# A change to a kernel

A Trainium2 kernel in raw Bass. Each change is traced through the code before it is run; then its result is given, and at the end why.

## The inputs

From the reference program:

~~~python
D_MODEL = 1024
BATCH = 1
SEQ = 512
DEPTH = 2
DEC_BATCH = 8
DEC_SEQ = 8
PAST_LEN = 1024
PAGE_SIZE = 128
N_META = 16
N_BRANCH = 4
BRANCH_W = 256
D_FF = 2816
CONV_C = 256
CONV_K = 31
RET_HEADS = 4
RET_DK = 64
RET_DV = 64
GLA_HEADS = 4
GLA_DK = 32
GLA_DV = 64
GLA_RANK = 16
GLA_TAU = 16.0
DIFF_HEADS = 4
DIFF_HD = 32
DIFF_VD = 2 * DIFF_HD
REL_BUCKETS = 32
REL_MAX_DIST = 128
CHUNK = 128
Q_BLOCK = 128
ROPE_BASE = 10000.0
EPS = 1e-6
IN_SIZES = (CONV_C, CONV_C,
            RET_HEADS * RET_DK, RET_HEADS * RET_DK, RET_HEADS * RET_DV, RET_HEADS * RET_DV,
            GLA_HEADS * GLA_DK, GLA_HEADS * GLA_DK, GLA_HEADS * GLA_DV, GLA_HEADS * GLA_DV, GLA_RANK,
            DIFF_HEADS * 2 * DIFF_HD, DIFF_HEADS * 2 * DIFF_HD, DIFF_HEADS * DIFF_VD,
            N_BRANCH * D_MODEL)
N_IN = sum(IN_SIZES)
kernel_name = "hybrid_gated_branch_decoder_step"
~~~

The reference program's inputs, by name, type and shape:

~~~text
x_prompt: float32 [1, 512, 1024]
x_sample: float32 [8, 8, 1024]
cache_k: float32 [2, 80, 128, 4, 64]
cache_v: float32 [2, 80, 128, 4, 64]
page_table: int32 [8, 8]
state_ret: float32 [2, 8, 4, 64, 64]
state_gla: float32 [2, 8, 4, 32, 64]
state_conv: float32 [2, 8, 30, 256]
meta_tokens: float32 [16, 1024]
rel_bias: float32 [32, 4]
norm_ffn1: float32 [2, 1024]
ffn1_gate: float32 [2, 1024, 2816]
ffn1_up: float32 [2, 1024, 2816]
ffn1_down: float32 [2, 2816, 1024]
norm_mix: float32 [2, 1024]
w_in: float32 [2, 1024, 7184]
b_in: float32 [2, 7184]
conv_w: float32 [2, 31, 256]
conv_b: float32 [2, 256]
conv_ln_g: float32 [2, 256]
conv_ln_b: float32 [2, 256]
ret_gn: float32 [2, 4, 64]
gla_alpha_w: float32 [2, 16, 128]
gla_alpha_b: float32 [2, 128]
gla_gn: float32 [2, 4, 64]
q_norm: float32 [2, 32]
k_norm: float32 [2, 32]
lam_q1: float32 [2, 32]
lam_k1: float32 [2, 32]
lam_q2: float32 [2, 32]
lam_k2: float32 [2, 32]
diff_subln: float32 [2, 64]
w_branch: float32 [2, 4, 256, 1024]
w_out: float32 [2, 1024, 1024]
norm_ffn2: float32 [2, 1024]
ffn2_gate: float32 [2, 1024, 2816]
ffn2_up: float32 [2, 1024, 2816]
ffn2_down: float32 [2, 2816, 1024]
~~~

## The kernel

This version passes the check below. Parts that the changes do not touch are left out, as marked.

~~~python
from contextlib import ExitStack
import math
import numpy as np
import concourse.bass as bass
from concourse import mybir
F32 = mybir.dt.float32
F32R = mybir.dt.float32r
U32 = mybir.dt.uint32
I32 = mybir.dt.int32
ALU = mybir.AluOpType
ACT = mybir.ActivationFunctionType
AX_X = mybir.AxisListType.X
ds = bass.ds
P = 128
D, FF, DEPTH = 1024, 2816, 2
KD, KF = D // P, FF // P
NB, NT = 8, 8
META, SEQ = 16, 512
TS = NB * NT
T = TS + META + SEQ
HALF = T // 2
LP = META + SEQ
PAST, PAGE = 1024, 128
PAGES = PAST // PAGE
POOL = NB * PAGES * 5 // 4
H = 4
# ... lines 27 to 31 left out
WINDOWS = 5
# ... lines 33 to 47 left out
DQ, DK, RQ, RK, GQ, GK, RG, GR, CG, CA = 0, 2, 4, 6, 8, 9, 10, 12, 14, 16
NZ = len(Z_COLS)
# ... lines 50 to 56 left out
P_CB, P_LG, P_LB = P_CW + 2 * CK, P_CW + 2 * CK + 2, P_CW + 2 * CK + 4
# ... lines 58 to 64 left out
REL = PAST + NT
RL = REL + 127
SKEW = P - 1 + LP
GAMMA = [1.0 - 2.0 ** (-5 - h) for h in range(H)]
LEVELS = (128, 64, 32, 16, 8, 4, 2)
def window(w):
    return (0, TS + META) if w == 0 else (TS + META + P * (w - 1), P)
level_items = [(n, w) for n in range(len(LEVELS) + 1) for w in range(WINDOWS)
               if w or n == 0 or LEVELS[n - 1] <= META]
def items_through(n):
    return sum(m <= n for m, _ in level_items)
def level_start(b):
    return 0 if b <= NT else TS if b <= META else TS + META
def split_cols(ap):
    return ap.rearrange("p (h t) -> p h t", h=2)
def build(nc, h_in, wstream, wlow, params, vbias, cache_k, cache_v, page_table, st_ret, st_gla,
# ... lines 81 to 84 left out
    skewed = nc.dram_tensor("bias_skewed", (P * (H * SKEW + 1),), F32).ap()
    gate_rows = nc.dram_tensor("gate_rows", (KD, P, EARLY, T), F32).ap()
    h_rows = nc.dram_tensor("h_rows", (P, STAGES, T), F32).ap()
    with ExitStack() as ctx:
# ... lines 89 to 112 left out
        ssum = keep("ssum", [P, 2 * NB * (CK - 1 + NT)])[:, 0:T]
# ... lines 114 to 119 left out
        pages = keep("pages", [1, NB * PAGES], I32)
        assert at <= nc.sbuf_usable_end, at
        TB = 4 * T
        Z = place("Z", [P, NZ, T], F32, arena)
        V = place("V", [P, WINDOWS, 768], F32, arena + NZ * TB)
        od = place("od", [P, 2, T], F32, arena + NZ * TB + 15360)
        work = arena + NZ * TB + 15360 + 2 * TB
        GL = V[96:112, 0, 0:T]
# ... lines 128 to 137 left out
        s_bias = area("s_bias", [P, PAST + NT], 32768)
        new_bias = area("new_bias", [P, 4, TS], 36896)
        new_mask = area("new_mask", [P, 4, TS], 37920)
        qbd = area("qbd", [P, 2, NB, 32], 38944)
# ... lines 142 to 145 left out
        s_half = area("s_half", [P, 2, 2 * NT], 49952)
        p_bias = area("p_bias", [P, H, LP], 0)
# ... lines 148 to 152 left out
        dec = area("dec", [P, H, P], 27264)
        dec0 = area("dec0", [P, H, 80], 29312)
        gq = area("gq", [P, 2, 208], 30592)
        gk = area("gk", [P, 2, 208], 32256)
        seqs = area("seqs", [P, NB], 33920)
        ss = area("ss", [P, 2, NB, P], 33984)
        vm = area("vm", [P, 2, NB, P], 42176)
        rqh = area("rqh", [P, 2, T], 0)
        rkh = area("rkh", [P, 2, T], 4736)
        rtmp = area("rtmp", [P, 2, 2, T], 9472)
        rkt = area("rkt", [P, WINDOWS, 2, P], 9472)
# ... lines 164 to 168 left out
        g_kt = area("g_kt", [P, WINDOWS, P], 9472)
        g_sc = area("g_sc", [P, WINDOWS, 512], 12032)
        g_vm = area("g_vm", [P, NB, 256], 22272)
# ... lines 172 to 174 left out
        g_ss = area("g_ss", [P, NB, 256], 39552)
        aw = area("aw", [P, P], 50368)
        g_seqs = area("g_seqs", [P, NB], 31488)
# ... lines 178 to 183 left out
        ue_s = place("ue_s", [P, 2, NB, CK - 1 + NT], F32, sum_room)
# ... lines 185 to 202 left out
        ps = ctx.enter_context(nc.psum_tensor("ps", [P, 8, 512], F32))
# ... lines 204 to 254 left out
        ret_tables_loaded = msem("ret_tables_loaded")
        rope_swapped, rope_turned, ret_scaled, ret_blocks, ret_keys, ret_scores, ret_decayed, ret_mixed, ret_evac, ret_update, ret_state = (
            msem(n) for n in ("rope_swapped", "rope_turned", "ret_scaled", "ret_blocks", "ret_keys", "ret_scores",
                              "ret_decayed", "ret_mixed", "ret_evac", "ret_update", "ret_state"))
        ret_spread, ret_s_update, ret_s_state = msem("ret_spread"), msem("ret_s_update"), msem("ret_s_state")
        decay_tables_loaded, gla_tables_loaded = msem("decay_tables_loaded"), msem("gla_tables_loaded")
        alpha_taken, masks_loaded = msem("alpha_taken"), msem("level_masks_loaded")
        alpha_product, alpha_log, gla_summed, gla_exp_b, gla_diff, gla_exp_last, gla_scaled, gla_blocks, gla_keys = (
            msem(n) for n in ("alpha_product", "alpha_log", "gla_summed", "gla_exp_b", "gla_diff", "gla_exp_last",
                              "gla_scaled", "gla_blocks", "gla_keys"))
        lvl_diff, lvl_exp, lvl_ready, lvl_scores, lvl_taken = (msem("level_" + n) for n in ("diff", "exp", "ready", "scores", "taken"))
        gla_mixed, gla_evac, gla_update, gla_state, gla_spread, gla_s_update, gla_s_state = (
# ... lines 267 to 290 left out
        POOL_LOADS = ((vb_loaded, 1), (low_loaded, 1), (attn_tables_loaded, 9), (prompt_bias_loaded, 1),
                      (ret_tables_loaded, 8), (decay_tables_loaded, 2), (masks_loaded, 2), (gla_tables_loaded, 2), (conv_loaded, 2),
# ... lines 293 to 371 left out
        def _(pl):
# ... lines 373 to 387 left out
            pl.dma_start(bass.AP(tensor=skewed.tensor, offset=skewed.offset, ap=[[H * SKEW + 1, P], [SKEW, H], [1, SKEW]]),
                         bass.AP(tensor=scratch.tensor, offset=scratch.offset + RL - SKEW, ap=[[0, P], [2 * RL, H], [1, SKEW]])
# ... lines 390 to 392 left out
            with pl.Fori(0, DEPTH) as l:
# ... lines 394 to 397 left out
                pl.dma_start(vb[:, :], vbias[ds(l, 1)].to_broadcast([P, 768])).then_inc(vb_loaded, 16)
# ... lines 399 to 405 left out
                for t in range(NT):
                    src = bass.AP(tensor=scratch.tensor, offset=scratch.offset + NT - 1 - t,
                                  ap=[[RL, 16], [1, PAST + NT]])
                    pl.dma_start(s_bias[t:P - NT + t + 1:NT, :], src).then_inc(attn_tables_loaded, 16)
# ... lines 410 to 412 left out
                pl.dma_start(v_out[ds(l, 1), 0:80, 0:1].rearrange("a p w n -> (a p) (w n)"), V[0:80, 0, 512:768]).then_inc(mixers_stored, 16)
                pl.dma_start(v_out[ds(l, 1), :, 1:WINDOWS].rearrange("a p w n -> (a p) w n"), V[:, 1:WINDOWS, 512:768]).then_inc(mixers_stored, 16)
# ... lines 415 to 419 left out
                for j in range(2):
                    pl.dma_start(convs_out[ds(l, 1), :, j:j + 1].rearrange("a p j b r -> (a p) (j b) r"),
                                 ue_s[:, j, :, NT:NT + CK - 1]).then_inc(mixers_stored, 16)
# ... lines 423 to 426 left out
                src = bass.AP(tensor=skewed.tensor, offset=skewed.offset + P - 1, ap=[[H * SKEW, P], [SKEW, H], [1, LP]])
                pl.dma_start(p_bias[:, :, :], src).then_inc(prompt_bias_loaded, 16)
                pl.wait_ge(sample_placed, 4)
                pl.dma_start(rope[:, :, :], c_rope).then_inc(ret_tables_loaded, 16)
                pl.dma_start(perm[:, :], c_perm).then_inc(ret_tables_loaded, 16)
                pl.dma_start(dec[:, :, :], c_dec).then_inc(ret_tables_loaded, 16)
                pl.dma_start(dec0[0:80, :, :], c_dec0).then_inc(ret_tables_loaded, 16)
                pl.dma_start(gq[:, :, :], c_gq).then_inc(ret_tables_loaded, 16)
                pl.dma_start(gk[:, :, :], c_gk).then_inc(ret_tables_loaded, 16)
                pl.dma_start(seqs[0:TS, :], c_seq).then_inc(ret_tables_loaded, 16)
                pl.dma_start(ss[:, :, :, :], st_ret[ds(l, 1)].rearrange("a p j b n -> (a p) j b n")).then_inc(ret_tables_loaded, 16)
                pl.dma_start(aw[96:112, :], params[ds(l, 1), 0:16, P_AW:P_AW + P].rearrange("a p n -> (a p) n")).then_inc(decay_tables_loaded, 16)
                pl.wait_ge(prompt_scores, WINDOWS * H)
# ... lines 440 to 443 left out
                pl.wait_ge(ret_state, WINDOWS)
                pl.dma_start(ret_out[ds(l, 1)].rearrange("a p j n -> (a p) j n"), rst[:, :, :]).then_inc(mixers_stored, 16)
                pl.wait_ge(ret_s_state, 1)
                pl.dma_start(rets_out[ds(l, 1)].rearrange("a p j b n -> (a p) j b n"), ss[:, :, :, :]).then_inc(mixers_stored, 16)
                pl.wait_ge(mixers_stored, 16 * (MIXER_STORES - 2))
                pl.dma_start(g_ss[:, :, :], st_gla[ds(l, 1)].rearrange("a p b n -> (a p) b n")).then_inc(gla_tables_loaded, 16)
                pl.dma_start(g_seqs[0:TS, :], c_seq).then_inc(gla_tables_loaded, 16)
                pl.wait_ge(gla_state, WINDOWS)
# ... lines 452 to 467 left out
        def _(act):
# ... lines 469 to 519 left out
            def link(ins):
                chain[0] += 1
                ins.then_inc(scalar_chain, 1)
# ... lines 523 to 540 left out
            def attention_sample(l):
# ... lines 542 to 555 left out
                for p in range(4):
# ... lines 557 to 566 left out
                    if p == 0:
# ... lines 568 to 570 left out
                        for j in range(2):
                            act.wait_ge(conv_loaded, 32)
                            act.wait_ge(conv_gated, j + 1)
                            act.activation(ue_s[:, j, :, CK - 1:CK - 1 + NT], glu[:, j, 0:TS].rearrange("p (b t) -> p b t", b=NB),
# ... lines 575 to 585 left out
            def prompt_steps():
                return [(j, h) for j in range(WINDOWS) for h in range(H)]
            def attention_prompt(l):
                def exps(x):
                    n = META if x < H else P
                    ns = META + P * (x // H)
# ... lines 592 to 619 left out
            def retention(l):
# ... lines 621 to 628 left out
                for w in range(WINDOWS):
                    n = window(w)[1]
                    act.wait_ge(ret_blocks, w + 1)
                    act.activation(rkt[0:n, w, :, :], ps[0:n, w % 2, 0:256].rearrange("p (j c) -> p j c", j=2), ACT.Copy).then_inc(ret_keys, 1)
# ... lines 633 to 645 left out
            def gla(l):
                for w in range(WINDOWS):
                    n = window(w)[1]
                    act.wait_ge(gla_blocks, w + 1)
                    act.activation(g_kt[0:n, w, :], ps[0:n, 4 + w % 2, 0:P], ACT.Copy).then_inc(gla_keys, 1)
# ... lines 651 to 668 left out
            def head_norms(l):
                gate_out(l, 20)
                act.wait_ge(lvl_scores, len(level_items))
# ... lines 672 to 754 left out
        def _(pe):
            def products(p, slot, blocks, k0, xh, xl, start=True, stop=True, wh=None, wl=None):
                wh = w_hi[:, slot, :, :] if wh is None else wh
                wl = w_lo[:, slot, :, :] if wl is None else wl
                for k in range(blocks[0], blocks[1]):
                    for n, (wp, xp) in enumerate(((wh, xh), (wl, xh), (wh, xl))):
                        for half in range(2):
                            mm = pe.matmul(ps[:, 2 * p + half, 0:HALF], wp[:, k, :],
                                           xp[:, k0 + k - blocks[0], half * HALF:(half + 1) * HALF],
# ... lines 764 to 768 left out
            def sum_tile(p, mat, tile, start=True, stop=True):
                for half in range(2):
                    mm = pe.matmul(ps[:, 2 * p + half, 0:HALF], mat, tile[:, half * HALF:(half + 1) * HALF], start=start, stop=stop)
# ... lines 772 to 869 left out
            def attention_sample(l):
# ... lines 871 to 883 left out
                for p in range(4):
# ... lines 885 to 913 left out
                    for r0 in (0, 64):
                        mm = pe.matmul(ps[r0:r0 + 64, 5, 0:256], s_turn[0:TS, 8, r0:r0 + 64], V[0:TS, 0, 512:768], start=False, stop=True)
# ... lines 916 to 920 left out
            def attention_prompt(l):
                steps = [(j, h) for j in range(WINDOWS) for h in range(H)]
# ... lines 923 to 937 left out
                def outputs(x):
# ... lines 939 to 944 left out
                    for s in range(j):
                        pe.matmul(out, V[:, s + 1, vc:vc + 64], p_turn[:, x % 2, s * P:(s + 1) * P], start=s == 0, stop=False)
                    pe.matmul(out, V[64:64 + META, 0, vc:vc + 64], p_meta[64:64 + META, x % 2, 0:n],
# ... lines 948 to 965 left out
                    if x:
                        outputs(x - 1)
                outputs(len(steps) - 1)
            def retention(l):
                pe.wait_ge(prompt_evac, 10)
                pe.wait_ge(decay_tables_loaded, 16 * 2)
                for half in range(2):
                    mm = pe.matmul(ps[:, 4 + half, 0:HALF], aw[96:112, :], GL[:, half * HALF:(half + 1) * HALF], start=True, stop=True)
                mm.then_inc(alpha_product, 1)
                pe.wait_ge(ret_tables_loaded, 16 * 8)
                for t in range(4):
                    if t >= 2:
                        pe.wait_ge(rope_turned, t - 1)
                    sum_tile(t % 2, perm[:, :], Z[:, RQ + t, :]).then_inc(rope_swapped, 1)
                early_gates(l, 8)
                pe.wait_ge(ret_scaled, 1)
                for w in range(WINDOWS):
                    c0, n = window(w)
                    if w >= 2:
                        pe.wait_ge(ret_keys, w - 1)
                    pe.transpose(ps[0:n, w % 2, 0:P], rkh[:, 0, c0:c0 + n], ident[:, :])
                    pe.transpose(ps[0:n, w % 2, P:2 * P], rkh[:, 1, c0:c0 + n], ident[:, :]).then_inc(ret_blocks, 1)
                def scores(w):
                    c0, n = window(w)
                    for h in range(H):
                        r0 = 64 * (h % 2)
                        mm = pe.matmul(ps[0:n, h % 2, h // 2 * n:(h // 2 + 1) * n], Z[r0:r0 + 64, RK + h // 2, c0:c0 + n],
                                       Z[r0:r0 + 64, RQ + h // 2, c0:c0 + n], start=True, stop=True)
                    mm.then_inc(ret_scores, 1)
                pe.wait_ge(ret_keys, WINDOWS)
                scores(0)
                for w in range(WINDOWS):
                    c0, n = window(w)
                    early_gates(l, 2)
                    pe.wait_ge(ret_decayed, w + 1)
                    if w + 1 < WINDOWS:
                        scores(w + 1)
                    if w == 0:
                        pe.wait_ge(alpha_taken, 1)
                    if w >= 2:
                        pe.wait_ge(ret_evac, w - 1)
                    if w:
                        pe.wait_ge(ret_state, w)
                    for j in range(2):
                        out = ps[:, 2 + w % 2, P * j:P * j + n]
                        for i in range(2):
                            h = 2 * j + i
                            pe.matmul(out[64 * i:64 * i + 64, :], V[0:n, w, 64 * h:64 * h + 64], rsc[0:n, w % 2, h * n:(h + 1) * n],
                                      start=True, stop=True)
                        if w:
# ... lines 1016 to 1023 stand in the diff
                        mm = pe.matmul(ps[:, 4 + w % 2, P * j:P * j + P], rkt[r0:r0 + rows, w, j, :], V[r0:r0 + rows, w, P * j:P * j + P],
                                       start=True, stop=True)
                    mm.then_inc(ret_update, 1)
# ... lines 1027 to 1036 stand in the diff
                for w in range(WINDOWS):
                    c0, n = window(w)
                    if w == 0:
                        pe.wait_ge(ret_evac, WINDOWS)
                    if w >= 2:
                        pe.wait_ge(gla_keys, w - 1)
                    pe.transpose(ps[0:n, 4 + w % 2, 0:P], g_kh[:, c0:c0 + n], ident[:, :]).then_inc(gla_blocks, 1)
                early_gates(l, 8)
                pe.wait_ge(ret_s_state, 1)
                for idx, (n, w) in enumerate(level_items):
                    c0, cols = window(w)
                    pe.wait_ge(lvl_ready, n + 1)
                    if idx:
                        pe.wait_ge(lvl_taken, idx)
                    if idx == 1:
                        pe.wait_ge(gla_keys, WINDOWS)
                    for h in range(H):
                        if n == 0:
                            k, q = Z[32 * h:32 * h + 32, GK, :], Z[32 * h:32 * h + 32, GQ, :]
                        else:
                            k, q = g_kl[32 * h:32 * h + 32, n % 2, :], g_ql[32 * h:32 * h + 32, n % 2, :]
                        mm = pe.matmul(ps[0:cols, h, 0:cols], k[:, c0:c0 + cols], q[:, c0:c0 + cols], start=True, stop=True)
                    mm.then_inc(lvl_scores, 1)
                    early_gates(l, 1)
                pe.wait_ge(lvl_taken, len(level_items))
                pe.wait_ge(gla_tables_loaded, 16 * 2)
                for w in range(WINDOWS):
                    c0, n = window(w)
                    if w >= 2:
                        pe.wait_ge(gla_evac, w - 1)
                    if w:
                        early_gates(l, 3 if w == 1 else 4)
                        pe.wait_ge(gla_state, w)
                    for j in range(2):
                        out = ps[:, w % 2, P * j:P * j + n]
                        for i in range(2):
                            h = 2 * j + i
                            pe.matmul(out[64 * i:64 * i + 64, :], V[0:n, w, 256 + 64 * h:320 + 64 * h], g_sc[0:n, w, h * n:(h + 1) * n],
                                      start=True, stop=True)
                        if w:
                            mm = pe.matmul(out, g_st[:, P * j:P * j + P], g_qh[:, c0:c0 + n], start=False, stop=True, skip_group_check=True)
                        else:
                            for b in range(NB):
                                mm = pe.matmul(out[:, NT * b:NT * b + NT], g_ss[:, b, P * j:P * j + P], g_qh[:, NT * b:NT * b + NT],
                                               start=False, stop=True, skip_group_check=True)
                    mm.then_inc(gla_mixed, 1)
                    r0, rows = (64, META) if w == 0 else (0, P)
                    pe.matmul(ps[:, 2 + w % 2, 0:256], g_kt[r0:r0 + rows, w, :], V[r0:r0 + rows, w, 256:512], start=True, stop=True).then_inc(gla_update, 1)
# ... lines 1085 to 1092 stand in the diff
                pe.wait_ge(gla_s_state, 1)
                pe.wait_ge(gla_evac, WINDOWS)
                pe.wait_ge(conv_done, 1)
                for j in range(2):
                    sum_tile(j, ones[:, 1, :], branch_tiles[2 + j]).then_inc(hn_summed, 1)
                for j in range(2):
                    mm = sum_tile(2, ones[:, 0, :], branch_tiles[j], start=j == 0, stop=j == 1)
                mm.then_inc(hn_summed, 1)
                for i, (banks, width, tiles) in enumerate(HEAD_NORMS):
                    pe.wait_ge(hn_squared, i + len(tiles))
                    if i < 3:
                        pe.wait_ge(hn_centered, (1, 2, 4)[i])
                    else:
                        pe.wait_ge(hn_log_ready, i - 2)
                    for n in range(len(tiles)):
                        mm = sum_tile(banks, ones[:, 0 if width == 256 else 1, :], hn_sq[:, (i + n) % 4, :], start=n == 0, stop=n == len(tiles) - 1)
                    mm.then_inc(hn_totalled, 1)
                    if i in (3, 6):
                        early_gates(l, 8)
            def gates(l):
                pe.wait_ge(hn_log_ready, 7)
                pe.sem_inc(phases_entered, 1)
                with pe.Fori(0, 2) as i:
                    for mm in range(4):
                        m = i * 4 + mm
                        quad, slot = l * QUADS + U_MERGE // RING + i * 2 + mm // 2, mm % 2 * 2
                        unit_ready(quad, slot)
                        pe.wait_ge(gate_tanh, m + KD * EARLY)
                        products(3, slot, (0, 8), 0, x_hi, x_lo).then_inc(units_multiplied, 1)
                        unit_ready(quad, slot + 1)
                        pe.wait_ge(br_split, 8)
                        for b in range(4):
                            if b in (0, 3):
                                pe.wait_ge(branch_taken, m * 4 + 4 + b // 3)
                            last = products(BRANCH_BANKS[b], slot + 1, (2 * b, 2 * b + 2), 2 * b, br_hi, br_lo)
                            last.then_inc(*((branch_products, 1) if b < 3 else (units_multiplied, 1)))
                pe.wait_ge(branch_taken, 4 * KD + 4)
                pe.drain().then_inc(mixers_left, 1)
            pe.sem_inc(units_multiplied, RING)
            pe.wait_ge(consts_loaded, 16 * CONSTS)
            pe.wait_ge(bias_row_made, 1)
            for n, c in enumerate(range(0, RL, 512)):
                mm = pe.matmul(ps[0:16, 4 + n, 0:min(512, RL - c)], rb[0:33, :], bucket[0:33, c:min(c + 512, RL)], start=True, stop=True)
            mm.then_inc(bias_row_made, 1)
            pe.wait_ge(bias_row_made, 3)
            with pe.Fori(0, DEPTH) as l:
                gate_up(l, 0, U_FFN1)
                residual(l, 0, U_DOWN1, DOWN_BLOCKS, hid_hi, hid_lo, l * 2 * KF)
                norm(l, 1)
                project(l)
                attention_sample(l)
# ... lines 1144 to 1152 left out
        def _(v):
# ... lines 1154 to 1224 left out
            def link(ins):
                chain[0] += 1
                ins.then_inc(vector_chain, 1)
                v.wait_ge(vector_chain, chain[0])
            def project(l):
# ... lines 1230 to 1232 left out
                for g in range(3):
                    for w in range(WINDOWS):
# ... lines 1235 to 1241 left out
                        v.tensor_tensor(V[0:n, w, 256 * g:256 * g + 256], ps[0:n, idx % 8, 0:256], vb[0:n, 256 * g:256 * g + 256], ALU.add).then_inc(v_ready, 1)
# ... lines 1243 to 1251 left out
            def attention_sample(l):
# ... lines 1253 to 1264 left out
                for j in range(2):
                    for g in range(4):
                        ins = v.tensor_copy(qbd[32 * g:32 * g + 32, j, :, 8 * g:8 * g + 8],
                                            Z[32 * g:32 * g + 32, DQ + j, 0:TS].rearrange("p (b t) -> p b t", b=NB))
                ins.then_inc(queries_placed, 1)
# ... lines 1270 to 1272 left out
                link(v.tensor_tensor(new_bias[:, :, :].rearrange("p a (b s) -> p a b s", s=NT),
                                     new_mask[:, :, :].rearrange("p a (b s) -> p a b s", s=NT),
                                     s_bias[:, None, None, PAST:PAST + NT].to_broadcast([P, 4, NB, NT]), ALU.add))
                part = early_taps // 9
                for p in range(4):
# ... lines 1278 to 1300 left out
                    for h2 in range(2):
                        for j in range(2):
# ... lines 1303 to 1305 left out
                            ins = v.tensor_tensor(od[64 * h2:64 * h2 + 64, j, 2 * NT * p:2 * NT * (p + 1)].rearrange("p (b t) -> p b t", b=2),
                                                  s_half[64 * h2:64 * h2 + 64, j, :].rearrange("p (b t) -> p b t", b=2), rows[:, :, c + 8:c + 16], ALU.add)
                    ins.then_inc(sample_placed, 1)
# ... lines 1309 to 1312 left out
            early_taps = len(taps) - steps_taps * WINDOWS * H
# ... lines 1314 to 1317 left out
                v.wait_ge(conv_gated, 2)
                v.memset(ue_p[:, :, 0:CK - 1], 0.0).then_inc(conv_gated, 1)
            def conv_taps(first, end):
                if first == 0:
                    v.wait_ge(conv_rows, 4)
                    v.wait_ge(conv_gated, 3)
                for n in range(first, end):
                    k, j, part = taps[n]
                    tap = prm[:, P_CW + CK * j + k:P_CW + CK * j + k + 1]
                    if part:
                        src = ue_p[:, j, k:k + LP]
                        dst = Z[:, CG + j, TS:T]
                    else:
                        src = ue_s[:, j, :, k:k + NT]
                        dst = Z[:, CG + j, 0:TS].rearrange("p (b t) -> p b t", b=NB)
                    if k == 0:
                        v.tensor_scalar(dst, src, tap, prm[:, P_CB + j:P_CB + j + 1], ALU.mult, ALU.add).then_inc(conv_steps, 1)
                    else:
                        v.wait_ge(conv_steps, n - 3)
                        v.scalar_tensor_tensor(dst, src, tap, dst, ALU.mult, ALU.add).then_inc(conv_steps, 1)
            def gate_low(l, f):
                split_low(l * QUADS + (U_GATES + f) // RING + 1, f % RING)
            def attention_prompt(l):
                steps = [(j, h) for j in range(WINDOWS) for h in range(H)]
                def biased(x):
                    j, h = steps[x]
                    n = META if j == 0 else P
                    ns = META + P * j
                    t0 = 0 if j == 0 else META + P * (j - 1)
                    v.wait_ge(prompt_scores, x + 1)
                    if x >= 2:
                        v.wait_ge(prompt_turned, x - 1)
                    for i in range(2):
                        src = ps[0:n, 2 * i:2 * i + 2, :].rearrange("p b c -> p (b c)")[:, 0:ns]
                        ins = v.tensor_tensor_reduce(out=p_prob[0:n, x % 2, i, 0:ns], in0=src, in1=p_bias[0:n, h, LP - P - t0:LP - P - t0 + ns],
                                                     scale=ATT_SCALE, scalar=-3e38, op0=ALU.add, op1=ALU.max, accum_out=small[0:n, x % 2, 4 + i:5 + i])
                    link(ins)
                    v.tensor_scalar(small[0:n, x % 2, 0:2], small[0:n, x % 2, 4:6], -1.0, None, ALU.mult).then_inc(prompt_max, 1)
                v.wait_ge(z_ready, NZ + 1)
                v.wait_ge(prompt_bias_loaded, 16)
                v.wait_ge(sample_turned, 4)
                biased(0)
                for x, (j, h) in enumerate(steps):
                    n = META if j == 0 else P
                    ns = META + P * j
                    v.wait_ge(prompt_exp, 2 * (x + 1))
                    sums = small[0:n, x % 2, 2:4]
                    link(v.reciprocal(sums, sums))
                    link(v.tensor_tensor(sums[:, 1:2], sums[:, 1:2], coef[0:n, 4:5], ALU.mult))
                    one, two = p_prob[0:n, x % 2, 0, 0:ns], p_prob[0:n, x % 2, 1, 0:ns]
                    link(v.tensor_scalar(one, one, sums[:, 0:1], None, ALU.mult))
# ... lines 1369 to 1374 stand in the diff
                v.wait_ge(conv_steps, len(taps))
                v.sem_inc(conv_done, 1)
            def by_window(ap, j=None):
                return ap[:, TS + META:T].rearrange("p (w t) -> p w t", t=P)
            def retention(l):
                v.wait_ge(ret_tables_loaded, 16 * 8)
                v.wait_ge(prompt_pt, 20)
                v.wait_ge(prompt_pv, 20)
                for t in range(4):
                    a, b = rtmp[:, t % 2, 0, :], rtmp[:, t % 2, 1, :]
                    scale = 1.0 if t < 2 else 64 ** -0.5
                    v.scalar_tensor_tensor(a, Z[:, RQ + t, :], scale, rope[:, 0, :], ALU.mult, ALU.mult)
                    v.wait_ge(rope_swapped, t + 1)
                    link(v.scalar_tensor_tensor(split_cols(b), pair(t % 2), scale, split_cols(rope[:, 1, :]), ALU.mult, ALU.mult))
                    v.tensor_tensor(Z[:, RQ + t, :], a, b, ALU.add).then_inc(rope_turned, 1)
                gate_low(l, 9)
                v.wait_ge(rope_turned, 4)
                v.memset(rst[:, :, :], 0.0)
                for src, table, dst in ((RQ, gq, rqh), (RK, gk, rkh)):
                    for j in range(2):
                        v.tensor_tensor(dst[:, j, 0:80], Z[:, src + j, 0:80], table[:, j, 0:80], ALU.mult)
                        ins = v.tensor_tensor(by_window(dst[:, j, :]), by_window(Z[:, src + j, :]),
                                              table[:, j:j + 1, 80:208].to_broadcast([P, 4, P]), ALU.mult)
                ins.then_inc(ret_scaled, 1)
                def decayed(w):
                    n = window(w)[1]
                    v.wait_ge(ret_scores, w + 1)
                    if w >= 2:
                        v.wait_ge(ret_mixed, w - 1)
                    table = dec[:, :, :] if w else dec0[0:80, :, :]
                    src = ps[0:n, 0:2, 0:2 * n].rearrange("p i (j t) -> p i j t", j=2)
                    v.tensor_tensor(rsc[0:n, w % 2, 0:H * n].rearrange("p (j i t) -> p i j t", j=2, i=2), src,
                                    table.rearrange("p (j i) t -> p i j t", j=2), ALU.mult).then_inc(ret_decayed, 1)
                v.wait_ge(decay_tables_loaded, 16 * 2)
                v.wait_ge(alpha_log, 1)
                link(v.scalar_tensor_tensor(g_eb, g_eb, 0.0, g_b, ALU.min, ALU.subtract))
                link(v.tensor_scalar(g_eb, g_eb, 1.0 / 16, None, ALU.mult))
                v.tensor_tensor_scan(g_b, reset, g_eb, 0.0, ALU.mult, ALU.add).then_inc(gla_summed, 1)
                v.wait_ge(gla_summed, 1)
                for c0, n, size in ((0, NB, NT), (TS, 1, META), (TS + META, 4, P)):
                    src = g_b[:, c0:c0 + n * size].rearrange("p (n t) -> p n t", n=n)
                    ins = v.tensor_tensor(g_rest[:, c0:c0 + n * size].rearrange("p (n t) -> p n t", n=n),
                                          src[:, :, size - 1:size].to_broadcast([P, n, size]), src, ALU.subtract)
                ins.then_inc(gla_diff, 1)
                link(v.tensor_scalar(Z[:, GQ, :], Z[:, GQ, :], 32 ** -0.5, None, ALU.mult))
                decayed(0)
                for w in range(WINDOWS):
                    if w + 1 < WINDOWS:
                        decayed(w + 1)
                    v.wait_ge(ret_mixed, w + 1)
                    v.wait_ge(ret_update, w + 1)
                    if w == 2:
                        v.wait_ge(gla_exp_b, 1)
                        v.tensor_tensor(g_qh[:, :], Z[:, GQ, :], g_eb, ALU.mult)
                        v.wait_ge(gla_exp_last, 1)
                        v.tensor_tensor(g_kh[:, :], Z[:, GK, :], g_rest, ALU.mult).then_inc(gla_scaled, 1)
                    if w:
                        v.wait_ge(ret_state, w)
                    for h in range(H):
                        j, r = h // 2, 64 * (h % 2)
                        block_ = rst[r:r + 64, j, r:r + 64]
                        ins = v.scalar_tensor_tensor(block_, block_, float(GAMMA[h] ** P), ps[r:r + 64, 4 + w % 2, P * j + r:P * j + r + 64], ALU.mult, ALU.add)
                    ins.then_inc(ret_state, 1)
# ... lines 1438 to 1452 stand in the diff
                link(v.memset(g_st[:, :], 0.0))
                v.memset(Z[:, 0:4, :], 0.0).then_inc(lvl_ready, 1)
                gate_low(l, 12)
                v.wait_ge(masks_loaded, 16 * 2)
                v.wait_ge(mixers_stored, 16 * (MIXER_STORES - 2))
                def difference(n):
                    size = LEVELS[n]
                    c0 = level_start(size)
                    src = g_b[:, c0:T].rearrange("p (n b) -> p n b", b=size)
                    if n == 1:
                        v.wait_ge(gla_scaled, 1)
                    if n >= 2:
                        v.wait_ge(lvl_ready, n)
                    v.tensor_tensor(g_e[:, n % 2, c0:T].rearrange("p (n b) -> p n b", b=size), src,
                                    src[:, :, size // 2 - 1:size // 2].to_broadcast([P, (T - c0) // size, size]), ALU.subtract).then_inc(lvl_diff, 1)
                def take(n):
                    for idx, (m, w) in enumerate(level_items):
                        if m != n:
                            continue
                        cols = window(w)[1]
                        v.wait_ge(lvl_scores, idx + 1)
                        src = ps[0:cols, 0:4, 0:cols]
                        dst = g_sc[0:cols, w, 0:H * cols].rearrange("p (h t) -> p h t", h=H)
                        m0 = max(n - 3, 0)
                        mask = (lvl[:, n:n + 1, :] if w else lvl0[0:80, m0:m0 + 1, :]).to_broadcast([cols, H, cols])
                        if n == 0:
                            v.tensor_tensor(dst, src, mask, ALU.mult).then_inc(lvl_taken, 1)
                        else:
                            v.copy_predicated(dst, mask.bitcast(U32), src).then_inc(lvl_taken, 1)
                difference(0)
                for n, size in enumerate(LEVELS):
                    c0 = level_start(size)
                    def half(ap, part):
                        view = ap[:, c0:T].rearrange("p (n b) -> p n b", b=size)
                        return view[:, :, size // 2:size] if part else view[:, :, 0:size // 2]
                    if n + 1 < len(LEVELS):
                        difference(n + 1)
                    v.wait_ge(lvl_exp, 2 * (n + 1))
                    if n >= 2:
                        v.wait_ge(lvl_scores, items_through(n - 1))
                    v.tensor_tensor(half(g_kl[:, (n + 1) % 2, :], 0), half(Z[:, GK, :], 0), half(g_e[:, n % 2, :], 0), ALU.mult)
                    v.tensor_tensor(half(g_ql[:, (n + 1) % 2, :], 1), half(Z[:, GQ, :], 1), half(g_e[:, n % 2, :], 1), ALU.mult).then_inc(lvl_ready, 1)
                    if n:
                        v.wait_ge(lvl_taken, items_through(n - 1))
                    take(n)
                    if n % 2 == 0:
# ... lines 1499 to 1504 stand in the diff
                    v.wait_ge(gla_update, w + 1)
                    if w:
                        v.wait_ge(gla_state, w)
                    last = window(w)[0] + window(w)[1] - 1
                    for h in range(H):
                        block_ = g_st[32 * h:32 * h + 32, 64 * h:64 * h + 64]
                        ins = v.scalar_tensor_tensor(block_, block_, g_eb[32 * h:32 * h + 32, last:last + 1],
                                                     ps[32 * h:32 * h + 32, 2 + w % 2, 64 * h:64 * h + 64], ALU.mult, ALU.add)
# ... lines 1513 to 1520 stand in the diff
                    ins = v.tensor_tensor(block_, block_, decay, ALU.mult)
                gate_low(l, 20)
                link(ins)
# ... lines 1524 to 1530 stand in the diff
                v.sem_inc(branch_taken, 4)
                v.wait_ge(conv_steps, len(taps))
                for i, (tile, banks, width) in enumerate(((2, 0, 64), (3, 1, 64), (0, 2, 256), (1, 2, 256))):
                    v.wait_ge(hn_summed, min(i, 2) + 1)
                    x = split_cols(branch_tiles[tile])
                    v.scalar_tensor_tensor(x, pair(banks), -1.0 / width, x, ALU.mult, ALU.add).then_inc(hn_centered, 1)
                for n, c in enumerate((RG, RG + 1, GR, GR + 1)):
                    v.wait_ge(act_tanh, n + 1)
                    v.scalar_tensor_tensor(Z[:, c, :], Z[:, TG + n, :], 1.0, Z[:, c, :], ALU.add, ALU.mult).then_inc(silu_ready, 1)
                gate_low(l, 21)
                v.tensor_tensor(coef[:, 6:7], prm[:, P_SUB:P_SUB + 1], prm[:, P_LI1:P_LI1 + 1], ALU.mult).then_inc(silu_ready, 1)
                v.wait_ge(silu_ready, 5)
                v.wait_ge(hn_centered, 4)
                def normed(i):
                    v.wait_ge(hn_root_ready, i + 1)
                    for tile, c in HEAD_NORMS[i][2]:
                        gain = coef[:, 6:7] if i < 2 else prm[:, c:c + 1]
                        ins = v.scalar_tensor_tensor(tile, tile, gain, hn_root[:, i % 4, :], ALU.mult, ALU.mult)
                    ins.then_inc(hn_normed, 1)
                for i in range(7):
                    if i == 4:
                        gate_low(l, 22)
                    normed(i)
                v.wait_ge(hn_normed, 7)
                for j in range(2):
                    ins = v.tensor_scalar(Z[:, CG + j, :], Z[:, CG + j, :], prm[:, P_LB + j:P_LB + j + 1], None, ALU.add)
                ins.then_inc(conv_done, 1)
                v.sem_inc(br_ready, 2)
                for b, c in ((4, GR), (5, GR + 1), (2, RG), (3, RG + 1)):
                    v.scalar_tensor_tensor(branch_tiles[b], Z[:, c, :], 0.5, branch_tiles[b], ALU.mult, ALU.mult).then_inc(br_ready, 1)
            def branches(l):
                def low(n):
                    b = FINISHED[n]
                    v.wait_ge(br_high, n + 1)
                    v.tensor_tensor(br_lo[:, b, :], branch_tiles[b], br_hi[:, b, :].bitcast(F32), ALU.subtract).then_inc(br_split, 1)
                v.wait_ge(br_ready, 6)
                for n in range(4):
                    low(n)
                gate_low(l, 23)
                for n in range(2):
                    v.wait_ge(act_tanh, 5 + n)
                    link(v.tensor_scalar(hn_root[:, n, :], hn_root[:, n, :], 1.0, 0.5, ALU.add, ALU.mult))
                    v.tensor_tensor(branch_tiles[n], branch_tiles[n], hn_root[:, n, :], ALU.mult).then_inc(br_ready, 1)
                v.wait_ge(br_ready, 8)
                for n in range(4, 8):
                    low(n)
            def gates(l):
                v.wait_ge(mixers_stored, 16 * MIXER_STORES)
                clear_sum(3 * l + 3)
                with v.Fori(0, 2) as i:
# ... lines 1581 to 1641 left out
def constants():
    f = np.float32
    col = np.arange(T)
    pos = np.where(col < TS, PAST + col % NT, col - TS).astype(np.int32)
# ... lines 1646 to 1660 left out
    chunk = np.where(a < TS, a // NT, NB)
# ... lines 1662 to 1664 left out
    step = np.where(c < TS, c % NT, np.where(c < 80, c - TS, c - 80))
    size = np.where(c < TS, NT, np.where(c < 80, META, P))
# ... lines 1667 to 1669 left out
    seq = (np.arange(TS)[:, None] // NT == np.arange(NB)[None, :]).astype(f)
    starts = (col < TS) & (col % NT == 0) | (col == TS) | (col >= 80) & ((col - 80) % P == 0)
# ... lines 1672 to 1691 left out
    newmask = np.where(seq_of[:, :, None] == (np.arange(TS) // NT)[None, None, :], 0, NEG).astype(f)
# ... lines 1693 to 1709 left out
def layouts(a):
# ... lines 1711 to 1765 left out
    out["page_table"] = a["page_table"].reshape(1, NB * PAGES)
    sr = np.zeros((DEPTH, P, 2, NB, P), f)
    sg = np.zeros((DEPTH, P, NB, 256), f)
    for h in range(H):
# ... lines 1770 to 1773 left out
    out["st_conv"] = a["state_conv"].reshape(DEPTH, NB, CK - 1, 2, P).transpose(0, 4, 3, 1, 2)
    out["rel_bias"] = np.tile(np.repeat(np.concatenate([a["rel_bias"], np.full((1, H), NEG, f)], axis=0), 2, axis=1), (1, 2))
# ... lines 1776 to 1779 left out
_OUTS = [("y_out", (P, KD, T)), ("k_out", (DEPTH, P, 2, T)), ("v_out", (DEPTH, P, WINDOWS, 256)),
         ("ret_out", (DEPTH, P, 2, P)), ("rets_out", (DEPTH, P, 2, NB, P)), ("gla_out", (DEPTH, P, 256)),
         ("glas_out", (DEPTH, P, NB, 256)), ("conv_out", (DEPTH, P, 2, CK - 1)), ("convs_out", (DEPTH, P, 2, NB, CK - 1))]
def kernel(**inputs):
# ... lines 1784 to 1794 left out
    k = r["k_out"].transpose(0, 3, 2, 1).reshape(DEPTH, T, H, 64)
    v = r["v_out"]
    v_prompt = np.concatenate([v[:, TS:TS + META, 0], v[:, :, 1:].transpose(0, 2, 1, 3).reshape(DEPTH, SEQ, 256)], axis=1)
    ret_p = np.stack([r["ret_out"][:, 64 * (h % 2):64 * (h % 2) + 64, h // 2, 64 * (h % 2):64 * (h % 2) + 64] for h in range(H)], axis=1)
    ret_s = np.stack([r["rets_out"][:, 64 * (h % 2):64 * (h % 2) + 64, h // 2, :, 64 * (h % 2):64 * (h % 2) + 64].transpose(0, 2, 1, 3)
                      for h in range(H)], axis=2)
    gla_p = np.stack([r["gla_out"][:, 32 * h:32 * h + 32, 64 * h:64 * h + 64] for h in range(H)], axis=1)
    gla_s = np.stack([r["glas_out"][:, 32 * h:32 * h + 32, :, 64 * h:64 * h + 64].transpose(0, 2, 1, 3) for h in range(H)], axis=2)
    return (y[TS + META:].reshape(1, SEQ, D), y[:TS].reshape(NB, NT, D),
            k[:, TS:].reshape(DEPTH, 1, LP, H, 64), v_prompt.reshape(DEPTH, 1, LP, H, 64),
            k[:, :TS].reshape(DEPTH, NB, NT, H, 64), v[:, :TS, 0].reshape(DEPTH, NB, NT, H, 64),
            ret_p[:, None], ret_s, gla_p[:, None], gla_s,
            r["conv_out"].transpose(0, 3, 2, 1).reshape(DEPTH, 1, CK - 1, 256),
            r["convs_out"].transpose(0, 3, 4, 2, 1).reshape(DEPTH, NB, CK - 1, 256))
~~~

## The check

Each version is built for the chip and then run in the instruction-level simulator with its race detector on. The run must end, and the outputs must be finite and agree with the reference within bounds. A version can fail by a data race, a semaphore race, a deadlock, NaN or inf, wrong values, a read of memory that it has not written, or a refusal by the build. The simulator fills memory that was never written with NaN and refuses most reads of bytes that still belong to an earlier tile. The race detector takes semaphore waits and drains, with what follows from them, as order. Queue order serves between TensorE's matmuls and transposes, except in the row-tile case below; on another engine it does not order a compute instruction's write after an earlier compute instruction's read, whatever the distance. It also counts as data races, when nothing orders them, two engines on one PSUM bank and 32-partition quadrant, reads included; two matmuls from different row tiles of one tiling mode into one bank and quadrant; and two Pool instructions in which different Q7 cores both read or both write the same 16 partitions, the cores being counted from each operand's start partition. A wait on an engine's compute instruction covers its earlier compute instructions. Most reads of SBUF or PSUM bytes last written under another tensor's name are refused, padding included.

## Change 1, to the kernel above

~~~diff
--- before.py
+++ after.py
@@ -1016,8 +1016,9 @@
                             mm = pe.matmul(out, rst[:, j, :], rqh[:, j, c0:c0 + n], start=False, stop=True, skip_group_check=True)
                         else:
                             for b in range(NB):
-                                mm = pe.matmul(out[:, NT * b:NT * b + NT], ss[:, j, b, :], rqh[:, j, NT * b:NT * b + NT],
-                                               start=False, stop=True, skip_group_check=True)
+                                for r in (0, 64):
+                                    mm = pe.matmul(out[r:r + 64, NT * b:NT * b + NT], ss[r:r + 64, j, b, r:r + 64],
+                                                   rqh[r:r + 64, j, NT * b:NT * b + NT], start=False, stop=True, skip_group_check=True)
                     mm.then_inc(ret_mixed, 1)
                     r0, rows = (64, META) if w == 0 else (0, P)
                     for j in range(2):
@@ -1027,10 +1028,11 @@
                 early_gates(l, 6)
                 pe.wait_ge(ret_evac, WINDOWS)
                 pe.wait_ge(ret_spread, 1)
+                pe.wait_ge(ret_state, WINDOWS)
                 pe.wait_ge(ret_decayed, WINDOWS)
                 for j in range(2):
-                    for half in range(2):
-                        mm = pe.matmul(ps[:, 2 * j + half, :], rkt[0:TS, 0, j, :], vm[0:TS, j, 4 * half:4 * half + 4, :], start=True, stop=True)
+                    for r in (0, 64):
+                        mm = pe.matmul(ps[r:r + 64, j, :], rkt[0:TS, 0, j, r:r + 64], vm[0:TS, j, :, r:r + 64], start=True, stop=True)
                 mm.then_inc(ret_s_update, 1)
             def gla(l):
                 pe.wait_ge(gla_scaled, 1)
@@ -1085,8 +1087,9 @@
                 early_gates(l, 4)
                 pe.wait_ge(gla_evac, WINDOWS)
                 pe.wait_ge(gla_spread, 1)
-                for q in range(4):
-                    mm = pe.matmul(ps[:, q, :], g_kt[0:TS, 0, :], g_vm[0:TS, 2 * q:2 * q + 2, :], start=True, stop=True)
+                pe.wait_ge(gla_state, WINDOWS)
+                for h in range(H):
+                    mm = pe.matmul(ps[32 * h:32 * h + 32, 0, :], g_kt[0:TS, 0, 32 * h:32 * h + 32], g_vm[0:TS, :, 64 * h:64 * h + 64], start=True, stop=True)
                 mm.then_inc(gla_s_update, 1)
             def head_norms(l):
                 early_gates(l, 8)
@@ -1369,6 +1372,12 @@
                     v.scalar_tensor_tensor(one, two, sums[:, 1:2], one, ALU.mult, ALU.add).then_inc(prompt_attn, 1)
                     if x + 1 < len(steps):
                         biased(x + 1)
+                    if x == 7:
+                        v.wait_ge(ret_tables_loaded, 16 * 8)
+                        for i in range(2):
+                            ins = v.tensor_tensor(vm[0:TS, i, :, :], V[0:TS, 0:1, P * i:P * i + P].to_broadcast([TS, NB, P]),
+                                                  seqs[0:TS, :, None].to_broadcast([TS, NB, P]), ALU.mult)
+                        ins.then_inc(ret_spread, 1)
                     conv_taps(early_taps + steps_taps * x, early_taps + steps_taps * (x + 1))
                     if x and x % 2 == 0:
                         gate_low(l, x // 2 - 1)
@@ -1438,15 +1447,11 @@
                     if w == 0:
                         gate_low(l, 10)
                 gate_low(l, 11)
-                for j in range(2):
-                    ins = v.tensor_tensor(vm[0:TS, j, :, :], V[0:TS, 0:1, P * j:P * j + P].to_broadcast([TS, NB, P]),
-                                          seqs[0:TS, :, None].to_broadcast([TS, NB, P]), ALU.mult)
-                ins.then_inc(ret_spread, 1)
                 v.wait_ge(ret_s_update, 1)
                 for h in range(H):
                     j, r = h // 2, 64 * (h % 2)
                     block_ = ss[r:r + 64, j, :, r:r + 64]
-                    new = ps[r:r + 64, 2 * j:2 * j + 2, :].rearrange("p q (b n) -> p (q b) n", b=4)[:, :, r:r + 64]
+                    new = ps[r:r + 64, j, :].rearrange("p (b n) -> p b n", b=NB)
                     ins = v.scalar_tensor_tensor(block_, block_, float(GAMMA[h] ** NT), new, ALU.mult, ALU.add)
                 ins.then_inc(ret_s_state, 1)
             def gla(l):
@@ -1499,6 +1504,10 @@
                         gate_low(l, 13 + n // 2)
                 v.wait_ge(lvl_taken, items_through(len(LEVELS) - 1))
                 take(len(LEVELS))
+                v.wait_ge(gla_tables_loaded, 16 * 2)
+                v.wait_ge(lvl_taken, len(level_items))
+                v.tensor_tensor(g_vm[0:TS, :, :], V[0:TS, 0:1, 256:512].to_broadcast([TS, NB, 256]),
+                                g_seqs[0:TS, :, None].to_broadcast([TS, NB, 256]), ALU.mult).then_inc(gla_spread, 1)
                 gate_low(l, 17)
                 for w in range(WINDOWS):
                     v.wait_ge(gla_mixed, w + 1)
@@ -1513,8 +1522,6 @@
                     ins.then_inc(gla_state, 1)
                     if w in (1, 3):
                         gate_low(l, 18 + w // 2)
-                v.tensor_tensor(g_vm[0:TS, :, :], V[0:TS, 0:1, 256:512].to_broadcast([TS, NB, 256]),
-                                g_seqs[0:TS, :, None].to_broadcast([TS, NB, 256]), ALU.mult).then_inc(gla_spread, 1)
                 for h in range(H):
                     block_ = g_ss[32 * h:32 * h + 32, :, 64 * h:64 * h + 64]
                     decay = g_eb[32 * h:32 * h + 32, 0:TS].rearrange("p (b t) -> p b t", b=NB)[:, :, NT - 1:NT].to_broadcast([32, NB, 64])
@@ -1524,7 +1531,7 @@
                 v.wait_ge(gla_s_update, 1)
                 for h in range(H):
                     block_ = g_ss[32 * h:32 * h + 32, :, 64 * h:64 * h + 64]
-                    new = ps[32 * h:32 * h + 32, 0:4, :].rearrange("p q (b n) -> p (q b) n", b=2)[:, :, 64 * h:64 * h + 64]
+                    new = ps[32 * h:32 * h + 32, 0, :].rearrange("p (b n) -> p b n", b=NB)
                     ins = v.tensor_tensor(block_, block_, new, ALU.add)
                 ins.then_inc(gla_s_state, 1)
             def head_norms(l):
~~~

### Trace

**1. Hunks in order.**
- PE retention, w=0: the `ss` matmul splits into r=0 and r=64 (bank 2).
- PE retention tail: adds `pe.wait_ge(ret_state, WINDOWS)`; the update goes to banks 0 and 1 instead of 0 to 3.
- PE gla tail: adds `pe.wait_ge(gla_state, WINDOWS)`; four M=32 matmuls go into bank 0.
- DVE attention_prompt: at x==7 it waits `ret_tables_loaded`, writes `vm`, and increments `ret_spread`.
- DVE retention: that block is removed, and `new` is read from bank j.
- DVE gla: the `g_vm` write and `gla_spread` move ahead of the window loop, behind two waits.
- DVE gla tail: `new` is read from bank 0.

**2. Split product at w=0, values.** Is the state block diagonal, so that half the contraction suffices? `sr = np.zeros(...)` is filled per head in lines left out. The state update touches only `ss[r:r + 64, j, :, r:r + 64]`, and the host reads only those blocks back. The off-diagonal is therefore taken as zero, and output rows r..r+63 need only `ss` rows r..r+63 and the matching `rqh` rows. For j=0, b=0, r=64, the output is partitions 64:128, columns 0:8, with K=64 and M=64. Shapes agree.

**3. Split product, PSUM bits.** The head matmuls for i=0 and i=1 use `start=True` on partitions 0:64 and 64:128. The PSUM page says such a matmul clears the bank's bits on the quadrants it writes and sets its own columns. The n=80 columns of j=0 are set on all four quadrants before the eight b-slices accumulate. The j=1 start clears the j=0 bits only after j=0 has finished. The sums stand.

**4. Row tiles at w=0.** Do row tiles 0 and 64 share a bank and quadrant? r=0 writes quadrants 0 and 1; r=64 writes quadrants 2 and 3. They are disjoint. The preceding `V[0:n, ...]` matmul has K=80, hence a full-height tile, which is another tiling mode. `outputs` in the prompt phase likewise accumulates K=128 and then K=16 at row 64 into one `out`. The next user of bank 2 is w=2, after `pe.wait_ge(ret_evac, w - 1)`. Tile positions (0,0) and (64,64) match the operand and output starts. `ret_mixed` sits on the last matmul, and a wait on it covers the earlier ones.

**5. Retention state update.** For j=0, r=64: stationary `rkt[0:64, 0, 0, 64:128]`, moving `vm[0:64, 0, :, 64:128]` = 8×64 = 512 columns, output `ps[64:128, 0, :]`, one 2 KiB bank. All four matmuls use row tile 0, and each (bank, half) is written once. DVE reads `ps[r:r + 64, j, :]` as (b=8, n=64), the order the moving operand streams. Heads 0..3 map to (0,0), (0,64), (1,0), (1,64), as written. Values agree.

**6. Banks 0 and 1 before and after.** They last held the scores, read by `decayed`; `pe.wait_ge(ret_decayed, WINDOWS)` orders that, including the row-64 scores in bank 1. Afterwards PE writes banks 4 and 5 for the gla transposes, and touches bank 0 for level scores only after `pe.wait_ge(ret_s_state, 1)`. The banks used by `early_gates` are left out but unchanged.

**7. What the old `ret_spread` covered.** Previously that increment followed all `ret_state` work on DVE, so it also protected the reads of banks 4 and 5. With w=4, DVE reads bank 4, and the gla transpose at w=0 writes bank 4. The added `pe.wait_ge(ret_state, WINDOWS)` now orders this pair. Can it deadlock? The fifth increment needs `ret_mixed` 5, `ret_update` 5, `gla_exp_b` and `gla_exp_last`, none of which follows this PE wait. `gate_low(l, 11)` still comes after the loop without a PE wait in its way that changed.

**8. Early `vm`, inputs.** x=7 is j=1, h=3. `seqs` is among the eight loads counted by `v.wait_ge(ret_tables_loaded, 16 * 8)`. V window 0 was written by DVE itself in `project`. PE reads `V[0:TS, 0, 512:768]` for the sample phase, the last group, and DVE consumes that product, which covers the earlier columns; the exact PE wait is in lines left out. Can the pool fail to reach the loads? It issues `p_bias` first, which DVE has already waited on, then waits `sample_placed` 4, already reached. No cycle.

**9. Early `vm`, bytes.** `vm` covers 42176 to 50368. `s_half` at 49952 (128 bytes) lies inside and is read by DVE in the sample phase. On DVE, same-engine queue order does not order a write after a read. The pool issues the tables only after `pl.wait_ge(sample_placed, 4)`, and DVE waits on their completion, so the sample reads are ordered. Do prompt buffers lie there? Their lines are left out. `p_bias` ends at 8448, and `dec` through `ss` (27264 to 42176) load during the prompt phase, so the prompt set most likely sits below 27264. `aw` begins at 50368, just past. `g_ss` (39552 to 47744) overlaps, but its load follows the store after `ret_s_state`, hence after PE read `vm`.

**10. Early `g_vm`, bytes.** It covers 22272 to 30464, right after `g_sc` (12032 + 10240). `dec` and `dec0` overlap; their last DVE reads are covered through `ret_decayed`, PE, and `ret_s_update`. If masks overlap, `v.wait_ge(lvl_taken, len(level_items))` orders the last take. Now it is written before the loop, where `g_qh`, `g_st`, `g_sc`, `g_kt` and `g_eb` are live. `g_sc` and `g_kt` end by 22272. `g_eb` was already read after `g_vm` in the old order, so it is disjoint. The address of `g_qh` is left out; it is written at w==2 while `dec` is live, so it cannot be in 27264 to 29312 of this range. A clash in 22272 to 27264 is not excluded by printed lines. `g_st` was stored while the old `g_vm` could be written, which points to disjoint places.

**11. `g_vm` waits.** `g_seqs` and `g_ss` loads follow `mixers_stored` and need nothing from gla, so `gla_tables_loaded` arrives. The last take increments `lvl_taken` to its full count before the wait. No hang.

**12. Gla state update.** For h=3: stationary `g_kt[0:64, 0, 96:128]`, moving 8×64 = 512, output `ps[96:128, 0, :]`. One row tile and four column positions, each in its own quadrant; position 96 is legal by the tensor engine page. Bank 0 was last read by ACT, covered by `gla_evac` 5. The DVE reads of banks 2 and 3 that the old `gla_spread` covered are covered by `gla_state` 5. DVE adds (b, n) blocks matching the stream. Later `sum_tile` writes wait on `gla_s_state`.

**13. Weighing.** Shapes, values, bank ownership and replaced orderings all close. The riskiest new access is the early `vm` write over sample-phase bytes, closed by `ret_tables_loaded` through `pl.wait_ge(sample_placed, 4)`. The remaining doubt is unseen placement: `g_qh` or a prompt buffer under the moved writes, which would show as a race or stale name. The forecast is a pass.

Verdict before the run: it passes the check (chance of passing: 80 in 100).

### Result

The version passed the check. It also gave the right result on a Trainium2 chip.

## Why change 1 passed

A near version failed with a data race:

~~~text
PsumBankConflict: PSUM bank conflict (core 0): PE WRITE(ps) and the earlier DVE READ(ps) both use PSUM bank 4, partitions 0-31, and nothing orders them: the earlier instruction is DVE instruction #731 and engine PE is only synchronized with DVE instructions through #728.
Prior Instruction I-12933 : DVE TensorScalarPtr out=[dt.float32@rst_102_set+128:[[256, 64], [1, 64]]] in=[dt.float32@rst_102_set+128:[[256, 64], [1, 64]], 0.3664377159220373, dt.float32@ps_set+2176:[[4096, 64], [1, 64]]] op0=AluOpType.mult reverse0=False op1=AluOpType.add reverse1=False apply_transpose=False is_tensor_scalar_addr=False is_scalar_tensor_tensor=True is_tensor_tensor_scan=False negate_second_output=False 
[cut]
~~~

From that version to this one:

~~~diff
--- before.py
+++ after.py
@@ -1029,4 +1029,5 @@
                 pe.wait_ge(ret_evac, WINDOWS)
                 pe.wait_ge(ret_spread, 1)
+                pe.wait_ge(ret_state, WINDOWS)
                 pe.wait_ge(ret_decayed, WINDOWS)
                 for j in range(2):
@@ -1087,4 +1088,5 @@
                 pe.wait_ge(gla_evac, WINDOWS)
                 pe.wait_ge(gla_spread, 1)
+                pe.wait_ge(gla_state, WINDOWS)
                 for h in range(H):
                     mm = pe.matmul(ps[32 * h:32 * h + 32, 0, :], g_kt[0:TS, 0, 32 * h:32 * h + 32], g_vm[0:TS, :, 64 * h:64 * h + 64], start=True, stop=True)
~~~

The case could most easily have broken at the reads of update banks 4 and 5 by DVE. The retention loop ends with `scalar_tensor_tensor` reading `ps[..., 4 + w % 2, ...]`. At w=4 that is bank 4, and the first gla transpose writes `ps[0:n, 4 + w % 2, 0:P]`, bank 4 again.

Before the change, `ret_spread` was incremented after those reads, so `pe.wait_ge(ret_spread, 1)` ordered them. Moved to x == 7, it no longer does. `ret_evac` concerns banks 2 and 3, and the last `ret_decayed` increment comes before the w=4 reads. The added `pe.wait_ge(ret_state, WINDOWS)` restores the order, and no increment it needs depends on a later PE instruction.

The near version lacks this wait, and its message fits. Offset 2176 = 4·512 + 128 is bank 4, j=1. The scalar 0.36644 is `GAMMA[2] ** P`, so the read is h=2. PE was synchronized only through #728, the read is #731. The window (likely w=4) and the PE instruction (likely the w=0 transpose) are not named.

The rule, one bank and quadrant shared by two unordered engines, is in the message and the PSUM page. The same wait for gla covers banks 2 and 3; whether that one is needed is not run, and `gla_s_state` also comes after those reads.

The trace in hindsight. Step 7 decided it: it saw that the old `ret_spread` also covered the reads of banks 4 and 5, named the w=4 read against the w=0 transpose, and closed the pair with the added wait. The near version's message confirms that pair as far as it is printed.



Steps 9 and 10 rested on left-out placements ("most likely sits below 27264", the address of `g_qh`); the pass settles both doubts for the checker. Steps 2, 8 and 12 also leaned on left-out lines: the filling of `sr`, the PE wait on V, and the ACT reads behind `gla_evac`. Step 13 ranked the early `vm` write as riskiest, where the near version failed at the bank 4 read.

To carry over. When an instruction that increments a semaphore is moved earlier on its engine, list the earlier reads and writes, PSUM banks included, that the other engine's wait on it used to cover, and find a wait that still covers each before that engine's next conflicting access.
